# A change to a kernel

A Trainium2 kernel in raw Bass for eight cores. Each change is traced through the code before it is run; then its result is given, and at the end why.

## The inputs

From the reference program:

~~~python
D_MODEL = 1024
BATCH = 8
SEQ = 2048
DEPTH = 1
MIX_WIDTH = D_MODEL
CONV_WIDTH = MIX_WIDTH // 2
CONV_K = 3
RET_WIDTH = MIX_WIDTH - CONV_WIDTH
RET_HEADS = 4
RET_HEAD_DIM = RET_WIDTH // RET_HEADS
RET_CHUNK = 128
ROPE_BASE = 10000.0
N_IN_COLS = 3 * CONV_WIDTH + 4 * RET_WIDTH
D_FF = -(-8 * D_MODEL // (3 * 256)) * 256
DN_ALPHA = float((2 * DEPTH) ** 0.25)
DN_BETA = float((8 * DEPTH) ** -0.25)
LN_EPS = 1e-5
N_MOD = 6
def setup_inputs(seed: int = 0) -> dict:
    key = jax.random.key(seed)
    ks = jax.random.split(key, 16)
    d = D_MODEL
    f32 = jnp.float32
    x = jax.random.normal(ks[0], (BATCH, SEQ, d), f32)
    c = jax.random.normal(ks[1], (BATCH, d), f32)
    ada_w = jax.random.normal(ks[2], (DEPTH, d, N_MOD * d), f32) * d ** -0.5
    ada_b = jax.random.normal(ks[3], (DEPTH, N_MOD * d), f32) * 0.01
    w_in = jax.random.normal(ks[4], (DEPTH, d, N_IN_COLS), f32) * d ** -0.5
    v_lo = 3 * CONV_WIDTH + 2 * RET_WIDTH
    w_in = w_in.at[:, :, v_lo:v_lo + RET_WIDTH].multiply(DN_BETA)
    conv_w = jax.random.normal(ks[5], (DEPTH, CONV_K, CONV_WIDTH), f32) * CONV_K ** -0.5
    w_out = jax.random.normal(ks[6], (DEPTH, MIX_WIDTH, d), f32) * MIX_WIDTH ** -0.5 * DN_BETA
    ln1_g = 1.0 + 0.01 * jax.random.normal(ks[7], (DEPTH, d), f32)
    ln1_b = 0.01 * jax.random.normal(ks[8], (DEPTH, d), f32)
    w_gate = jax.random.normal(ks[9], (DEPTH, d, D_FF), f32) * d ** -0.5
    w_up = jax.random.normal(ks[10], (DEPTH, d, D_FF), f32) * d ** -0.5
    w_down = jax.random.normal(ks[11], (DEPTH, D_FF, d), f32) * D_FF ** -0.5 * DN_BETA
    ln2_g = 1.0 + 0.01 * jax.random.normal(ks[12], (DEPTH, d), f32)
    ln2_b = 0.01 * jax.random.normal(ks[13], (DEPTH, d), f32)
    return {"x": x, "c": c, "ada_w": ada_w, "ada_b": ada_b, "w_in": w_in,
            "conv_w": conv_w, "w_out": w_out, "ln1_g": ln1_g, "ln1_b": ln1_b,
            "w_gate": w_gate, "w_up": w_up, "w_down": w_down,
            "ln2_g": ln2_g, "ln2_b": ln2_b}
~~~

## The kernel

This version passes the check below. Parts that the changes do not touch are left out, as marked.

~~~python
import contextlib
import numpy as np
import ml_dtypes
import concourse.bass as bass
import concourse.mybir as mybir
from concourse.bass_utils import run_bass_kernel_spmd
F32 = mybir.dt.float32
BF16 = mybir.dt.bfloat16
U8 = mybir.dt.uint8
AF = mybir.ActivationFunctionType
ALU = mybir.AluOpType
D = 1024
NIN = 3584
DFF = 2816
NFC = DFF // 128
FF_GROUPS = [(0, 8), (8, 15), (15, 22)]
ALPHA = float(2.0 ** 0.25)
LN_EPS = 1e-5
HD = 128
L = 128
VEC_COL = {0: 0, 1: 4, 2: 8, 3: 12, 6: 16, 7: 20, 8: 24, 9: 28}
ADA_FIRST = [2, 3, 0, 1]
ADA_LATER = [4, 5, 6, 7, 8, 9, 10, 11]
class Arena:
    def __init__(self, nc, nbytes):
        self.t = nc.alloc_sbuf_tensor("arena", [128, nbytes], U8).ap()
        self.off = 0
        self.nbytes = nbytes
    def alloc(self, shape_free, dtype, at=None):
        n = int(np.prod(shape_free)) * {F32: 4, BF16: 2, U8: 1}[dtype]
        if at is None:
            at = self.off
            self.off += (n + 63) // 64 * 64
        assert at + n <= self.nbytes, ("arena overflow", at, n, self.nbytes)
        ap = self.t[:, at:at + n].bitcast(dtype)
        if len(shape_free) > 1:
            names = " ".join("d%d" % i for i in range(len(shape_free)))
            ap = ap.rearrange("p (%s) -> p %s" % (names, names), **{"d%d" % i: int(v) for i, v in enumerate(shape_free)})
        return ap
def fillers():
    F = {n: [] for n in range(18)}
    def x(n, tb, lo, hi):
        F[n] += [("x", 8 * tb + dc) for dc in range(lo, hi)]
    def conv(n, tb, cc):
        F[n] += [("c1", 4 * tb + cc), ("c2", 4 * tb + cc), ("c3", 4 * tb + cc)]
    def out(n, m):
        F[n] += [("out", m, 0), ("out", m, 1)]
    x(1, 1, 0, 4)
    F[1].append(("ada", 0))
    x(2, 1, 4, 8)
    F[2].append(("ada", 1))
    conv(2, 1, 0)
    conv(3, 1, 1)
    F[3].append(("ada", 2))
    conv(3, 1, 2)
    conv(3, 1, 3)
    x(4, 2, 0, 4)
    F[4].append(("ada", 3))
    x(5, 2, 4, 8)
    F[5].append(("ada", 4))
    conv(6, 2, 0)
    F[6].append(("ada", 5))
    conv(6, 2, 1)
    conv(7, 2, 2)
    F[7].append(("ada", 6))
    conv(7, 2, 3)
    x(8, 3, 0, 4)
    F[8].append(("ada", 7))
    x(9, 3, 4, 8)
    conv(10, 3, 0)
    conv(10, 3, 1)
    conv(11, 3, 2)
    conv(11, 3, 3)
    for n in range(12, 16):
        out(n, 2 * (n - 12))
        out(n, 2 * (n - 12) + 1)
    F[16] += [("h2", g) for g in range(8)]
    out(16, 8)
    F[17] += [("h2", g) for g in range(8, 16)]
    out(17, 9)
    return F
def ffn_order():
    P, loads = [], []
    k = 0
    def gu(gi, fi, b):
        nonlocal k
        P.append(("gu", k, len(loads) - 1, gi, fi, b))
        k += 1
# ... lines 89 to 91 left out
    for fi in range(8):
# ... lines 93 to 97 left out
    for fi in range(8):
# ... lines 99 to 104 left out
    for fi in range(7):
# ... lines 106 to 110 left out
    P.extend(("dn", 1, n) for n in range(16))
    for fi in range(7):
        loads.append((2, fi))
        gu(2, fi, 0)
        P.append(("fold", 15 + fi))
        gu(2, fi, 1)
    for fi in range(7):
        loads.append((2, fi))
        gu(2, fi, 2)
        P.append(("dn", 2, fi))
    P.append(("dn", 2, 7))
    for fi in range(7):
        loads.append((2, fi))
        gu(2, fi, 3)
        if fi in (1, 3, 5):
            P.append(("dn", 2, 8 + fi // 2))
    P.extend(("dn", 2, n) for n in range(11, 16))
    return P, loads
def build(S):
    NT = S // 128
    NB = S // 512
    assert S == 2048
    nc = bass.Bass("TRN2", target_bir_lowering=False)
    def din(name, shape, dt=F32):
        return nc.dram_tensor(name, list(shape), dt, kind="ExternalInput").ap()
    x_d = din("x", [S, D])
    c_d = din("c_l", [128, 8])
    adaw_d = din("ada_w", [D, 6 * D])
    adabT_d = din("ada_bT", [128, 48])
# ... lines 140 to 157 left out
    out_d = nc.dram_tensor("out", [S, D], F32, kind="ExternalOutput").ap()
    adaw_v = adaw_d.rearrange("(kc p) n -> p kc n", p=128)
    win_v = win_d.rearrange("(kc p) n -> p kc n", p=128)
    wg_v = wg_d.rearrange("(kc p) n -> p kc n", p=128)
    wu_v = wu_d.rearrange("(kc p) n -> p kc n", p=128)
    A = Arena(nc, 207 * 1024)
    def ln_bufs():
        return [dict(bn6=A.alloc([2, 6], F32), mv=A.alloc([2], F32), ve=A.alloc([1], F32),
                     rstd=A.alloc([1], F32), nmr=A.alloc([1], F32)) for i in range(2)]
# ... lines 167 to 183 left out
    l2 = ln_bufs()
    LN0 = A.off
    lng = A.alloc([D], F32)
    lnb = A.alloc([D], F32)
# ... lines 188 to 197 left out
    X0 = A.off
    xblk = A.alloc([4, D], F32)
    H0 = A.off
# ... lines 201 to 205 left out
    wgu = [A.alloc([2, 8, 128], BF16) for i in range(3)]
    K0 = A.off
# ... lines 208 to 218 left out
    rn = A.alloc([4, 128], F32)
    yret = A.alloc([512], BF16)
    U32 = A.alloc([4, 128], F32)
    U16 = A.alloc([4, 128], BF16)
    bn6 = A.alloc([4, 6], F32)
    mv = A.alloc([4, 2], F32)
    ve = A.alloc([4], F32)
    rstd = A.alloc([4], F32)
    nmr = A.alloc([4], F32)
    K1 = A.off
    R = [A.alloc([D], F32, at=W0 + 4096 * n if n < 14 else K0 + 4096 * (n - 14)) for n in range(NT)]
    h2T = [A.alloc([8, 512], BF16, at=X0 + 8192 * i if i < 2 else K0 + 8192 * (i - 1)) for i in range(NB)]
    xn3 = [A.alloc([D], F32, at=K0 + 24576 + 4096 * i) for i in range(2)]
    wgu.append(A.alloc([2, 8, 128], BF16, at=K0 + 32768))
    NW = 4
    adab = [A.alloc([8, 512], BF16, at=at) for at in (G0, Y0 + 24576, Y0 + 8192, Y0 + 16384)]
    Cs4 = [A.alloc([512], F32, at=Y0 + 8192 + 2048 * i) for i in range(3)] + [Cs]
    yv4 = [A.alloc([512], F32, at=Y0 + 8192 + 6144 + 2048 * i) for i in range(3)] + [yv]
    ub4 = [A.alloc([514], F32, at=at) for at in (Y0 + 20480, RN0, SG1)] + [ubuf]
    ps = [nc.alloc_psum_tensor("ps%d" % i, [128, 512], F32).ap() for i in range(8)]
    psb = [p.bitcast(BF16) for p in ps]
    names = (
        "d_c d_abT d_idf d_idb d_lnT d_gates d_mask d_x d_rope d_wst d_ln "
        "d_xt0 d_xt1 d_wgu0 d_wgu1 d_wgu2 d_wgu3 d_out0 d_out1 d_wd0 d_wd1 "
        "d_ada0 d_ada1 d_ada2 d_ada3 d_win0 d_win1 d_win2 d_win3 d_win4 d_win5 d_win6 "
        "pe_ada pe_x pe_qk pe_vg pe_c1 pe_c2 pe_c3 pe_trqk pe_S pe_r pe_T pe_try pe_out pe_h2 pe_gu pe_dn "
        "act_sc act_h act_v act_sg act_yT act_cs act_qkT act_u16 act_rn act_x1 act_h2 act_si act_x2 "
        "dve_z dve_mod dve_h dve_ada dve_m2 dve_rb dve_nmr dve_yret dve_u dve_pm dve_yv dve_yc dve_bn dve_mv dve_u32a dve_u32 "
        "dve_res dve_bn1 dve_mv1 dve_nmr1 dve_lng dve_lnb dve_a dve_dn dve_bn2 dve_mv2 dve_nmr2 dve_lng2 "
        "pl_c pl_ve pl_rstd pl_qk pl_wout pl_ve1 pl_rstd1 pl_wd pl_ve2 pl_rstd2 pl_lnb2"
    ).split()
    with contextlib.ExitStack() as st:
        s = {k: st.enter_context(nc.semaphore(k)) for k in names}
        d_ada = [s["d_ada%d" % i] for i in range(4)]
        d_win = [s["d_win%d" % i] for i in range(7)]
        d_xt = [s["d_xt%d" % i] for i in range(2)]
        d_wgu = [s["d_wgu%d" % i] for i in range(NW)]
        d_wd = [s["d_wd%d" % i] for i in range(2)]
        d_out = [s["d_out%d" % i] for i in range(2)]
        block = st.enter_context(nc.Block())
        FILL = fillers()
        ITEMS = [it for n in range(NT + 2) for it in FILL[n]]
        POS = {it: i for i, it in enumerate(ITEMS)}
        def ring(it):
            return (4, 7)[POS[it] % 2]
        P, LOADS = ffn_order()
        GU = [p[2:] for p in P if p[0] == "gu"]
        AUX = {p: i for i, p in enumerate(q for q in P if q[0] in ("out", "h2", "dn"))}
        AUXL = list(AUX)
        load_last = [max(k for k in range(len(GU)) if GU[k][0] == i) for i in range(len(LOADS))]
        load_first = [min(k for k in range(len(GU)) if GU[k][0] == i) for i in range(len(LOADS))]
        a_done = {(gi, b): max(k for k in range(len(GU)) if GU[k][1] == gi and GU[k][3] == b) + 1 for gi in range(3) for b in range(4)}
        def pair(p):
            return 4 if AUX[p] % 2 == 0 else 6
        @block.tensor
        def _(e):
            def mod_columns(slot, bk, col):
                for j in range(4):
                    for kc in range(8):
                        ins = e.matmul(ps[bk][:, col + j:col + j + 1], lhsT=adab[slot][:, kc, j * 128:(j + 1) * 128],
                                       rhs=sc_bf[:, kc:kc + 1], start=(kc == 0), stop=(kc == 7))
                ins.then_inc(s["pe_ada"], 1)
            def x_group(dc, bk):
                for t in range(4):
                    ins = e.transpose(ps[bk][:, t * 128:(t + 1) * 128], xblk[:, t, dc * 128:(dc + 1) * 128], identf)
                ins.then_inc(s["pe_x"], 1)
            def proj_conv(j, i, bk):
                tb, cc = divmod(i, 4)
                for kc in range(8):
                    ins = e.matmul(ps[bk], lhsT=win[:, j, kc, cc * 128:(cc + 1) * 128], rhs=hT[tb % 2][:, kc, :],
                                   start=(kc == 0), stop=(kc == 7))
                return ins
            def proj_tok(n, j0):
                tb, t = divmod(n, 4)
                for kc in range(8):
                    for j in (j0, j0 + 1):
                        ins = e.matmul(ps[j], lhsT=hT[tb % 2][:, kc, t * 128:(t + 1) * 128], rhs=win[:, 3 + j, kc, :],
                                       start=(kc == 0), stop=(kc == 7))
                return ins
# ... lines 298 to 319 left out
            def ring_free(i):
# ... lines 321 to 331 left out
                if it[0] == "out":
                    e.wait_ge(s["dve_res"], 2 * it[1] + it[2] + 1)
                if it[0] == "h2":
                    e.wait_ge(s["act_h2"], it[1] + 1)
            def out_half(m, half, bk):
                tb, t = divmod(m, 4)
                for kc in range(8):
                    ins = e.matmul(ps[bk], lhsT=yT[:, tb, kc, t * 128:(t + 1) * 128], rhs=wout[:, kc, half * 512:(half + 1) * 512],
                                   start=(kc == 0), stop=(kc == 7))
                ins.then_inc(s["pe_out"], 1)
            def h2_group(g, bk):
                tb, dc = divmod(g, 8)
                for t in range(4):
                    ins = e.transpose(ps[bk][:, t * 128:(t + 1) * 128], R[tb * 4 + t][:, dc * 128:(dc + 1) * 128], identf)
                ins.then_inc(s["pe_h2"], 1)
# ... lines 347 to 427 left out
                if 1 <= n <= NT:
                    if n >= 2:
                        e.wait_ge(s["act_yT"], n - 1)
                        e.wait_ge(s["act_u16"], n - 1)
                    for h in range(4):
                        o = ps[6][:, h * 128:(h + 1) * 128]
                        ins = e.matmul(o, lhsT=Pm[:, h, :], rhs=v_[:, h * 128:(h + 1) * 128], start=True, stop=(n == 1))
                        if n > 1:
                            ins = e.matmul(o, lhsT=qkT[:, h, :], rhs=U16[:, h, :], start=False, stop=True)
                    ins.then_inc(s["pe_r"], 1)
            def gate_up(k):
                li, gi, fi, b = GU[k]
                w, pb = li % NW, 2 * (k % 2)
                e.wait_ge(d_wgu[w], 32 * (li // NW + 1))
                if gi == 0:
                    e.wait_ge(s["act_h2"], 8 * (b + 1))
                if k == 1:
                    e.wait_ge(s["act_sg"], NT)
                if k >= 2:
                    e.wait_ge(s["dve_a"], k - 1)
                for gu in range(2):
                    for kc in range(8):
                        ins = e.matmul(ps[pb + gu], lhsT=wgu[w][:, gu, kc, :], rhs=h2T[b][:, kc, :], start=(kc == 0), stop=(kc == 7))
                    ins.then_inc(s["pe_gu"], 1)
            def pair_free(a):
                if a == 0:
# ... lines 454 to 458 left out
                if p[0] == "out":
                    e.wait_ge(s["dve_res"], 2 * p[1] + 2)
                if p[0] == "h2":
                    e.wait_ge(s["act_h2"], 8 * p[1] + 2 * p[2] + 2)
                if p[0] == "dn":
                    e.wait_ge(s["dve_dn"], 2 * NT * p[1] + 2 * p[2] + 2)
            def down(gi, n, pb):
                tb, t = divmod(n, 4)
                ng = FF_GROUPS[gi][1] - FF_GROUPS[gi][0]
                e.wait_ge(s["dve_a"], a_done[gi, tb])
                e.wait_ge(s["pl_wd"], FF_GROUPS[gi][1])
                for half in range(2):
                    for fi in range(ng):
                        ins = e.matmul(ps[pb + half], lhsT=aT[:, tb, fi, t * 128:(t + 1) * 128],
                                       rhs=wd_s[:, fi, half * 512:(half + 1) * 512], start=(fi == 0), stop=(fi == ng - 1))
                    ins.then_inc(s["pe_dn"], 1)
# ... lines 475 to 490 left out
        def _(e):
            e.wait_ge(s["d_c"], 16)
            e.activation(out=sc_bf, in_=c_s, func=AF.Silu).then_inc(s["act_sc"], 1)
            e.activation(out=sc_bc, in_=c_s.unsqueeze(2).to_broadcast([128, 8, 128]), func=AF.Silu).then_inc(s["act_sc"], 1)
            def h_evac(g, bk):
                tb, dc = divmod(g, 8)
                e.wait_ge(s["pe_x"], g + 1)
                e.activation(out=hT[tb % 2][:, dc, :], in_=ps[bk], func=AF.Identity,
                             bias=modT[:, dc:dc + 1], scale=modT[:, 8 + dc:9 + dc]).then_inc(s["act_h"], 1)
            e.wait_ge(s["dve_mod"], 2)
            for dc in range(4):
                h_evac(dc, dc + 1)
            for cc in range(4):
                e.wait_ge(s["pe_c1"], cc + 1)
                e.activation(out=Cs4[cc], in_=ps[cc], func=AF.Copy).then_inc(s["act_cs"], 1)
            def x1_norm(m):
                B = l1[m % 2]
                e.wait_ge(s["dve_nmr1"], m + 1)
                e.activation(out=R[m], in_=R[m], func=AF.Identity, bias=B["nmr"][:, 0:1],
                             scale=B["rstd"][:, 0:1]).then_inc(s["act_x1"], 1)
            def h2_evac(g, bk):
                tb, dc = divmod(g, 8)
                e.wait_ge(s["pe_h2"], g + 1)
                e.activation(out=h2T[tb][:, dc, :], in_=ps[bk], func=AF.Identity,
                             bias=mod2[:, 8 + dc:9 + dc], scale=mod2[:, dc:dc + 1]).then_inc(s["act_h2"], 1)
            def fill(it):
                if it[0] == "x":
                    h_evac(it[1], ring(it))
                elif it[0] == "c1":
                    e.wait_ge(s["pe_c1"], it[1] + 1)
                    e.wait_ge(s["dve_u"], it[1])
                    e.activation(out=Cs, in_=ps[ring(it)], func=AF.Copy).then_inc(s["act_cs"], 1)
                elif it[0] == "out" and it[2] == 1 and it[1] > 0:
                    x1_norm(it[1] - 1)
# ... lines 525 to 528 left out
            for n in range(NT + 2):
                if 1 <= n <= NT:
                    e.wait_ge(s["pe_trqk"], n)
                    e.activation(out=qkT.rearrange("p a b -> p (a b)"), in_=psb[5], func=AF.Copy).then_inc(s["act_qkT"], 1)
                if n >= 2:
                    e.wait_ge(s["dve_nmr"], n - 1)
                    e.wait_ge(s["dve_yret"], n - 2)
                    for h in range(4):
                        e.activation(out=rn[:, h, :], in_=ps[6][:, h * 128:(h + 1) * 128], func=AF.Identity,
                                     bias=nmr[:, h:h + 1], scale=rstd[:, h:h + 1]).then_inc(s["act_rn"], 1)
                if n < NT:
                    e.wait_ge(s["pe_vg"], n + 1)
                    e.activation(out=v_tm[n % 2], in_=ps[2], func=AF.Copy).then_inc(s["act_v"], 1)
                    if n >= 2:
                        e.wait_ge(s["dve_yret"], n - 1)
                    e.activation(out=sg[n % 2], in_=ps[3], func=AF.Silu).then_inc(s["act_sg"], 1)
                for it in FILL[n][:-1]:
                    fill(it)
                if n >= 2:
                    tb, t = divmod(n - 2, 4)
                    e.wait_ge(s["pe_try"], n - 1)
                    e.activation(out=yT[:, tb, 4:8, t * 128:(t + 1) * 128],
                                 in_=psb[6][:, 0:512].rearrange("p (h i) -> p h i", h=4), func=AF.Copy).then_inc(s["act_yT"], 1)
                for it in FILL[n][-1:]:
                    fill(it)
                if 1 <= n < NT:
                    e.wait_ge(s["dve_u32"], n)
                    e.wait_ge(s["pe_r"], n)
                    e.activation(out=U16, in_=U32, func=AF.Copy).then_inc(s["act_u16"], 1)
            def silu(k):
                e.wait_ge(s["pe_gu"], 2 * k + 1)
                if k >= 4:
                    e.wait_ge(s["dve_a"], k - 3)
                e.activation(out=sgate[k % 4], in_=ps[2 * (k % 2)], func=AF.Silu).then_inc(s["act_si"], 1)
            def x2_norm(n):
                B = l2[n % 2]
                e.wait_ge(s["dve_nmr2"], n + 1)
                if n >= 2:
                    e.wait_ge(d_out[n % 2], 16 * (n // 2))
                e.activation(out=xn3[n % 2], in_=R[n], func=AF.Identity, bias=B["nmr"][:, 0:1],
                             scale=B["rstd"][:, 0:1]).then_inc(s["act_x2"], 1)
            for p in P:
                if p[0] == "gu":
                    silu(p[1])
                elif p[0] == "out":
                    x1_norm(p[1] - 1)
                elif p[0] == "norm":
                    x1_norm(p[1])
                elif p[0] == "h2":
                    h2_evac(8 * p[1] + 2 * p[2], pair(p))
                    h2_evac(8 * p[1] + 2 * p[2] + 1, pair(p) + 1)
                elif p[0] == "dn" and p[1] == 2 and p[2] > 0:
                    x2_norm(p[2] - 1)
            x2_norm(NT - 1)
        @block.vector
        def _(e):
            e.memset(U32, 0.0)
            e.memset(halo, 0.0).then_inc(s["dve_z"], 1)
            def mod_add(blk, src, done):
                col = VEC_COL[blk]
                if blk in (8, 9):
                    e.scalar_tensor_tensor(out=modT[:, col:col + 4], in0=src, scalar=1.0, in1=abT[:, 4 * blk:4 * blk + 4],
                                           op0=ALU.add, op1=ALU.add).then_inc(done, 1)
                else:
                    e.tensor_tensor(out=modT[:, col:col + 4], in0=src, in1=abT[:, 4 * blk:4 * blk + 4], op=ALU.add).then_inc(done, 1)
            e.wait_ge(s["d_abT"], 16)
            e.wait_ge(s["pe_ada"], 4)
            e.tensor_tensor(out=modT[:, 0:8], in0=ps[0][:, 0:8], in1=abT[:, 0:8], op=ALU.add).then_inc(s["dve_mod"], 1)
            e.scalar_tensor_tensor(out=modT[:, 8:16], in0=ps[0][:, 8:16], scalar=1.0, in1=abT[:, 8:16],
                                   op0=ALU.add, op1=ALU.add).then_inc(s["dve_mod"], 1)
            for cc in range(4):
                ins = e.memset(ub4[cc][:, 0:2], 0.0)
            ins.then_inc(s["dve_z"], 1)
            e.wait_ge(s["dve_mod"], 2)
            for dc in range(4, 8):
                e.wait_ge(s["pe_x"], dc + 1)
                e.tensor_scalar(out=hT[0][:, dc, :], in0=ps[(dc + 1) % 8], scalar1=modT[:, 8 + dc:9 + dc],
                                scalar2=modT[:, dc:dc + 1], op0=ALU.mult, op1=ALU.add).then_inc(s["dve_h"], 1)
            def conv_u(i, bk, C, u):
                e.wait_ge(s["act_cs"], i + 1)
                e.wait_ge(s["pe_c2"], i + 1)
                e.tensor_tensor(out=u[:, 2:514], in0=ps[bk], in1=C, op=ALU.mult).then_inc(s["dve_u"], 1)
            def conv_taps(i, u, y):
                cc = i % 4
                e.wait_ge(s["dve_u"], i + 1)
                e.tensor_scalar(out=y, in0=u[:, 2:514], scalar1=convw[:, cc, 2:3], scalar2=None, op0=ALU.mult).then_inc(s["dve_yv"], 1)
                e.wait_ge(s["dve_yv"], 3 * i + 1)
                e.scalar_tensor_tensor(out=y, in0=u[:, 1:513], scalar=convw[:, cc, 1:2], in1=y,
                                       op0=ALU.mult, op1=ALU.add).then_inc(s["dve_yv"], 1)
                e.tensor_copy(out=halo[:, cc, :], in_=u[:, 512:514])
                e.wait_ge(s["dve_yv"], 3 * i + 2)
                e.scalar_tensor_tensor(out=y, in0=u[:, 0:512], scalar=convw[:, cc, 0:1], in1=y,
                                       op0=ALU.mult, op1=ALU.add).then_inc(s["dve_yv"], 1)
            def conv_out(i, bk, y):
                tb, cc = divmod(i, 4)
                e.wait_ge(s["pe_c3"], i + 1)
                e.wait_ge(s["dve_yv"], 3 * i + 3)
                e.tensor_tensor(out=yT[:, tb, cc, :], in0=ps[bk], in1=y, op=ALU.mult).then_inc(s["dve_yc"], 1)
            e.wait_ge(s["d_mask"], 48)
            e.wait_ge(s["dve_z"], 2)
# ... lines 629 to 633 left out
            def stats(src, B, bn, mvs, n):
                for half in range(2):
                    ins = e.bn_stats(out=B["bn6"][:, half, :], in_=src[:, half * 512:(half + 1) * 512])
                ins.then_inc(bn, 1)
                e.wait_ge(bn, n + 1)
                e.bn_aggr(out=B["mv"], in_=B["bn6"].rearrange("p a b -> p (a b)")).then_inc(mvs, 1)
            def shift_row(n, B, rstds, done):
                e.wait_ge(rstds, n + 1)
                e.scalar_tensor_tensor(out=B["nmr"], in0=B["mv"][:, 0:1], scalar=-1.0, in1=B["rstd"], op0=ALU.mult,
                                       op1=ALU.mult).then_inc(done, 1)
            def residual(m, half, bk):
                hs = slice(half * 512, (half + 1) * 512)
                if half == 0:
                    e.wait_ge(d_xt[m % 2], 16 * (m // 2 + 1))
                e.wait_ge(s["pe_out"], 2 * m + half + 1)
                e.scalar_tensor_tensor(out=R[m][:, hs], in0=xt[m % 2][:, hs], scalar=ALPHA, in1=ps[bk],
                                       op0=ALU.mult, op1=ALU.add).then_inc(s["dve_res"], 1)
            def row_stats1(m):
                e.wait_ge(s["dve_res"], 2 * m + 2)
                stats(R[m], l1[m % 2], s["dve_bn1"], s["dve_mv1"], m)
                if m > 0:
                    shift_row(m - 1, l1[(m - 1) % 2], s["pl_rstd1"], s["dve_nmr1"])
# ... lines 656 to 687 left out
            for n in range(NT + 2):
                if n >= 2:
                    e.wait_ge(s["pl_rstd"], n - 1)
                    e.scalar_tensor_tensor(out=nmr, in0=mv[:, :, 0], scalar=-1.0, in1=rstd, op0=ALU.mult,
                                           op1=ALU.mult).then_inc(s["dve_nmr"], 1)
                if n < NT:
                    e.wait_ge(s["pe_qk"], n + 1)
                    e.wait_ge(s["d_rope"], 16 * (n + 1))
                    for qi, (c0, s0) in enumerate(((0, 256), (768, 1024))):
# ... lines 697 to 701 left out
                        e.tensor_tensor(out=rA[qi], in0=src, in1=ctab, op=ALU.mult)
                        e.tensor_tensor(out=rB[qi], in0=src[:, :, ::-1, :], in1=stab, op=ALU.mult).then_inc(s["dve_rb"], 1)
                if n >= 2:
                    e.wait_ge(s["act_rn"], 4 * (n - 1))
                    e.wait_ge(s["pe_try"], n - 2)
                    e.tensor_tensor(out=yret, in0=rn.rearrange("p a b -> p (a b)"), in1=sg[n % 2],
                                    op=ALU.mult).then_inc(s["dve_yret"], 1)
                if 1 <= n <= NT:
                    e.wait_ge(s["pe_S"], n)
                    e.tensor_tensor(out=Pm, in0=ps[5].rearrange("p (h i) -> p h i", h=4),
                                    in1=maskT.unsqueeze(1).to_broadcast([128, 4, 128]), op=ALU.mult).then_inc(s["dve_pm"], 1)
                for it in FILL[n][:-1]:
                    fill(it)
                if 1 <= n < NT:
                    e.wait_ge(s["pe_T"], n)
                    if n > 1:
                        e.wait_ge(s["act_u16"], n - 1)
                    e.tensor_tensor(out=U32, in0=ps[5].rearrange("p (h i) -> p h i", h=4), in1=U32, op=ALU.add).then_inc(s["dve_u32a"], 1)
                    e.wait_ge(s["dve_u32a"], n)
                    e.tensor_tensor(out=U32, in0=U32, in1=gL4.unsqueeze(2).to_broadcast([128, 4, 128]), op=ALU.mult).then_inc(s["dve_u32"], 1)
                for it in FILL[n][-1:]:
                    fill(it)
# ... lines 724 to 732 left out
            def glu(k):
                li, gi, fi, b = GU[k]
                e.wait_ge(s["pe_gu"], 2 * k + 2)
                e.wait_ge(s["act_si"], k + 1)
                e.tensor_tensor(out=aT[:, b, fi, :], in0=ps[2 * (k % 2) + 1], in1=sgate[k % 4], op=ALU.mult).then_inc(s["dve_a"], 1)
            def affine_x1(n):
                if n == 0:
                    e.wait_ge(s["d_ln"], 32)
                e.wait_ge(s["pe_h2"], 8 * (n // 4 + 1))
                e.tensor_tensor(out=R[n], in0=R[n], in1=lng, op=ALU.mult).then_inc(s["dve_lng"], 1)
                e.wait_ge(s["dve_lng"], n + 1)
                e.tensor_tensor(out=R[n], in0=R[n], in1=lnb, op=ALU.add).then_inc(s["dve_lnb"], 1)
            def down_add(gi, n, pb):
                for half in range(2):
                    hs = slice(half * 512, (half + 1) * 512)
                    e.wait_ge(s["pe_dn"], 2 * NT * gi + 2 * n + half + 1)
                    if gi == 0:
                        e.wait_ge(s["dve_lnb"], n + 1)
                        e.scalar_tensor_tensor(out=R[n][:, hs], in0=R[n][:, hs], scalar=ALPHA, in1=ps[pb + half],
                                               op0=ALU.mult, op1=ALU.add).then_inc(s["dve_dn"], 1)
                    else:
                        e.wait_ge(s["dve_dn"], 2 * NT * (gi - 1) + 2 * n + half + 1)
                        e.tensor_tensor(out=R[n][:, hs], in0=ps[pb + half], in1=R[n][:, hs], op=ALU.add).then_inc(s["dve_dn"], 1)
            def affine_x2(n):
                e.wait_ge(s["act_x2"], n + 1)
                if n == 0:
                    e.wait_ge(s["d_ln"], 64)
                e.tensor_tensor(out=xn3[n % 2], in0=xn3[n % 2], in1=lng, op=ALU.mult).then_inc(s["dve_lng2"], 1)
            for p in P:
                if p[0] == "gu":
                    glu(p[1])
                elif p[0] == "out":
                    residual(p[1], 0, pair(p))
                    residual(p[1], 1, pair(p) + 1)
                    row_stats1(p[1])
                elif p[0] == "norm":
                    shift_row(p[1], l1[p[1] % 2], s["pl_rstd1"], s["dve_nmr1"])
                elif p[0] == "aff":
                    affine_x1(p[1])
                elif p[0] == "dn":
                    n = p[2]
                    down_add(p[1], n, pair(p))
                    if p[1] == 2:
                        e.wait_ge(s["dve_dn"], 2 * NT * 2 + 2 * n + 2)
                        stats(R[n], l2[n % 2], s["dve_bn2"], s["dve_mv2"], n)
                        if n > 0:
                            shift_row(n - 1, l2[(n - 1) % 2], s["pl_rstd2"], s["dve_nmr2"])
                        if n > 1:
                            affine_x2(n - 2)
            shift_row(NT - 1, l2[(NT - 1) % 2], s["pl_rstd2"], s["dve_nmr2"])
            affine_x2(NT - 2)
            affine_x2(NT - 1)
        @block.gpsimd
        def _(e):
            def ada_load(slot, blk):
                e.dma_start(out=adab[slot], in_=adaw_v[:, :, blk * 512:(blk + 1) * 512]).then_inc(d_ada[slot], 16)
            for i, blk in enumerate(ADA_FIRST):
                ada_load(i, blk)
            for j in range(7):
                e.dma_start(out=win[:, j, :, :], in_=win_v[:, :, j * 512:(j + 1) * 512]).then_inc(d_win[j], 16)
            e.memset(mhalf, -0.5).then_inc(s["pl_c"], 1)
            for j in range(2):
                e.wait_ge(s["pe_ada"], 4)
                ada_load(j, ADA_LATER[j])
            e.wait_ge(s["pl_c"], 1)
            def rstd_row(n, B, mvs, ves, rstds, normed):
                e.wait_ge(mvs, n + 1)
                if n >= 2:
                    e.wait_ge(normed, n - 1)
                e.tensor_scalar(out=B["ve"], in0=B["mv"][:, 1:2], scalar1=LN_EPS, scalar2=None, op0=ALU.add).then_inc(ves, 1)
                e.wait_ge(ves, n + 1)
                e.tensor_tensor(out=B["rstd"], in0=B["ve"], in1=mhalf[:, 0:1], op=ALU.pow).then_inc(rstds, 1)
            def wgu_load(i):
                gi, fi = LOADS[i]
                fc = FF_GROUPS[gi][0] + fi
                if i == NW - 1:
                    e.wait_ge(s["act_yT"], NT)
                if i >= NW:
                    e.wait_ge(s["pe_gu"], 2 * (load_last[i - NW] + 1))
                e.dma_start(out=wgu[i % NW][:, 0, :, :], in_=wg_v[:, :, fc * 128:(fc + 1) * 128]).then_inc(d_wgu[i % NW], 16)
                e.dma_start(out=wgu[i % NW][:, 1, :, :], in_=wu_v[:, :, fc * 128:(fc + 1) * 128]).then_inc(d_wgu[i % NW], 16)
            for n in range(NT + 2):
                if n >= 2:
                    e.wait_ge(s["dve_mv"], n - 1)
                    e.tensor_scalar(out=ve, in0=mv[:, :, 1], scalar1=LN_EPS, scalar2=None, op0=ALU.add).then_inc(s["pl_ve"], 1)
                    e.wait_ge(s["pl_ve"], n - 1)
                    e.wait_ge(s["act_rn"], 4 * (n - 2))
                    e.tensor_tensor(out=rstd, in0=ve, in1=mhalf, op=ALU.pow).then_inc(s["pl_rstd"], 1)
                if n < NT:
                    for qi in range(2):
                        e.wait_ge(s["dve_rb"], 2 * n + qi + 1)
                        e.tensor_tensor(out=qk_tm[n % 2][:, qi * 512:(qi + 1) * 512], in0=rA[qi].rearrange("p a b c -> p (a b c)"),
                                        in1=rB[qi].rearrange("p a b c -> p (a b c)"), op=ALU.add).then_inc(s["pl_qk"], 1)
                if 2 <= n < 8:
                    e.wait_ge(s["pe_ada"], 4 + n - 1)
                    ada_load(n % 2, ADA_LATER[n])
                if 5 <= n < 13:
                    kc = n - 5
                    e.wait_ge(s["d_wst"], 16 * (kc + 1))
                    e.wait_ge(s["dve_ada"], 2)
                    e.tensor_tensor(out=wout[:, kc, :], in0=wstage, in1=G_m, op=ALU.mult).then_inc(s["pl_wout"], 1)
                if n == 13:
                    for i in range(NW - 1):
                        wgu_load(i)
                for it in FILL[n]:
                    if it[0] == "out" and it[2] == 1:
                        rstd_row(it[1], l1[it[1] % 2], s["dve_mv1"], s["pl_ve1"], s["pl_rstd1"], s["act_x1"])
            def fold_down(fc):
                e.wait_ge(d_wd[fc % 2], 16 * (fc // 2 + 1))
                if fc == 0:
                    e.wait_ge(s["pe_out"], 2 * NT)
                    e.wait_ge(s["dve_ada"], 8)
                if fc in (8, 15):
                    e.wait_ge(s["pe_dn"], 2 * NT * (1 if fc == 8 else 2))
                gi = 0 if fc < 8 else 1 if fc < 15 else 2
                e.tensor_tensor(out=wd_s[:, fc - FF_GROUPS[gi][0], :], in0=wst3[fc % 2], in1=G_f, op=ALU.mult).then_inc(s["pl_wd"], 1)
            def affine_x2(n):
                e.wait_ge(s["dve_lng2"], n + 1)
                e.tensor_tensor(out=xn3[n % 2], in0=xn3[n % 2], in1=lnb, op=ALU.add).then_inc(s["pl_lnb2"], 1)
            for p in P:
                if p[0] == "gu":
                    li = p[2]
                    if load_first[li] == p[1] and NW - 1 <= li + 2 < len(LOADS):
                        wgu_load(li + 2)
                elif p[0] == "out":
                    rstd_row(p[1], l1[p[1] % 2], s["dve_mv1"], s["pl_ve1"], s["pl_rstd1"], s["act_x1"])
                elif p[0] == "fold":
                    fold_down(p[1])
                elif p[0] == "dn" and p[1] == 2:
                    n = p[2]
                    rstd_row(n, l2[n % 2], s["dve_mv2"], s["pl_ve2"], s["pl_rstd2"], s["act_x2"])
                    if n >= 2:
                        affine_x2(n - 2)
            affine_x2(NT - 2)
            affine_x2(NT - 1)
        @block.sync
        def _(e):
            def x_load(tb):
                for t in range(4):
                    n = tb * 4 + t
                    e.dma_start(out=xblk[:, t, :], in_=x_d[n * 128:(n + 1) * 128, :]).then_inc(s["d_x"], 16)
            def xt_load(m):
                if m >= 2:
                    e.wait_ge(s["dve_res"], 2 * (m - 1))
                e.dma_start(out=xt[m % 2], in_=x_d[m * 128:(m + 1) * 128, :]).then_inc(d_xt[m % 2], 16)
            e.dma_start(out=c_s, in_=c_d).then_inc(s["d_c"], 16)
            e.dma_start(out=identf, in_=identf_d).then_inc(s["d_idf"], 16)
# ... lines 880 to 890 left out
            for n in range(NT):
# ... lines 892 to 910 left out
                if n == 13:
                    e.wait_ge(s["pl_wout"], 8)
                    e.wait_ge(s["dve_yc"], NT)
                    e.dma_start(out=lng, in_=ln1g_d.partition_broadcast(128)[:, 0, :]).then_inc(s["d_ln"], 16)
                    e.dma_start(out=lnb, in_=ln1b_d.partition_broadcast(128)[:, 0, :]).then_inc(s["d_ln"], 16)
                if n >= 12:
                    xt_load(2 * (n - 12) + 2)
                    xt_load(2 * (n - 12) + 3)
            for m in range(10, NT):
                xt_load(m)
            e.wait_ge(s["dve_res"], 2 * NT)
            for fc in range(NFC):
                if fc >= 2:
                    e.wait_ge(s["pl_wd"], fc - 1)
                e.dma_start(out=wst3[fc % 2], in_=wd_d[fc * 128:(fc + 1) * 128, :]).then_inc(d_wd[fc % 2], 16)
                if fc == 10:
                    e.wait_ge(s["dve_lnb"], NT)
                    e.dma_start(out=lng, in_=ln2g_d.partition_broadcast(128)[:, 0, :]).then_inc(s["d_ln"], 16)
                    e.dma_start(out=lnb, in_=ln2b_d.partition_broadcast(128)[:, 0, :]).then_inc(s["d_ln"], 16)
            for n in range(NT):
                e.wait_ge(s["pl_lnb2"], n + 1)
                e.dma_start(out=out_d[n * 128:(n + 1) * 128, :], in_=xn3[n % 2]).then_inc(d_out[n % 2], 16)
            for i in range(2):
                e.wait_ge(d_out[i], 16 * (NT // 2))
    return nc
def _constants(S):
    NT = S // 128
    ident_f = np.eye(128, dtype=np.float32)
    ident_b = np.eye(128, dtype=np.float32).astype(ml_dtypes.bfloat16)
    j = np.arange(128)[:, None]
    i = np.arange(128)[None, :]
    maskT = (i >= j).astype(np.float32)
    h = np.arange(4, dtype=np.float64)
    log_g = np.log1p(-(2.0 ** (-5.0 - h)))
    gL = np.exp(log_g * L)
    gL4 = np.broadcast_to(gL[None, :], (128, 4)).astype(np.float32).copy()
    inv_freq = (10000.0 ** (-np.arange(0, HD, 2, dtype=np.float32) / np.float32(HD))).astype(np.float32)
    pos = np.arange(S, dtype=np.float32)
    ang = (pos[:, None] * inv_freq[None, :]).astype(np.float32)
    cos = np.cos(ang.astype(np.float64))
    sin = np.sin(ang.astype(np.float64))
    ii = (np.arange(S) % L).astype(np.float64)
    dq = np.exp(log_g[None, :] * ii[:, None])
    dk = np.exp(-log_g[None, :] * ii[:, None]) * (HD ** -0.5)
    rope = np.zeros((S, 1536), np.float64)
    cq = dq[:, :, None] * cos[:, None, :]
    sq = dq[:, :, None] * sin[:, None, :]
    ck = dk[:, :, None] * cos[:, None, :]
    sk = dk[:, :, None] * sin[:, None, :]
    rope[:, 0:256] = cq.reshape(S, 256)
    rope[:, 256:768] = np.stack([-sq, sq], axis=2).reshape(S, 512)
    rope[:, 768:1024] = ck.reshape(S, 256)
    rope[:, 1024:1536] = np.stack([-sk, sk], axis=2).reshape(S, 512)
    rope = rope.astype(np.float32).reshape(NT, 128, 1536)
    return dict(ident_f=ident_f, ident_b=ident_b, maskT=maskT, gL4=gL4, rope=rope)
_NC_CACHE = {}
def make_in_maps(S, x, c, ada_w, ada_b, w_in, conv_w, w_out, ln1_g, ln1_b, w_gate, w_up, w_down, ln2_g, ln2_b):
    B = x.shape[0]
# ... lines 969 to 986 left out
def kernel(x, c, ada_w, ada_b, w_in, conv_w, w_out, ln1_g, ln1_b, w_gate, w_up, w_down, ln2_g, ln2_b):
    x = np.asarray(x)
    B, S, _ = x.shape
    in_maps = make_in_maps(S, x, c, ada_w, ada_b, w_in, conv_w, w_out, ln1_g, ln1_b, w_gate, w_up, w_down, ln2_g, ln2_b)
    if S not in _NC_CACHE:
        _NC_CACHE[S] = build(S)
    nc = _NC_CACHE[S]
    res = run_bass_kernel_spmd(nc, in_maps, core_ids=list(range(B)))
    return np.stack([np.asarray(r["out"], dtype=np.float32) for r in res.results], axis=0)
~~~

## The check

Each version is built for the chip and then run in the instruction-level simulator with its race detector on. The run must end, and the outputs must be finite and agree with the reference within bounds. A version can fail by a data race, a semaphore race, a deadlock, NaN or inf, wrong values, a read of memory that it has not written, or a refusal by the build. The simulator fills memory that was never written with NaN and refuses most reads of bytes that still belong to an earlier tile.

## Change 1, to the kernel above

~~~diff
--- before.py
+++ after.py
@@ -120,11 +120,11 @@
         P.append(("dn", 2, fi))
     P.append(("dn", 2, 7))
     for fi in range(7):
-        loads.append((2, fi))
-        gu(2, fi, 3)
-        if fi in (1, 3, 5):
+        P.append(("gu", k, len(loads) - 7 + fi, 2, fi, 3))
+        k += 1
+        if fi % 2 == 0:
             P.append(("dn", 2, 8 + fi // 2))
-    P.extend(("dn", 2, n) for n in range(11, 16))
+    P.extend(("dn", 2, n) for n in range(12, 16))
     return P, loads
 def build(S):
     NT = S // 128
@@ -228,9 +228,10 @@
     K1 = A.off
     R = [A.alloc([D], F32, at=W0 + 4096 * n if n < 14 else K0 + 4096 * (n - 14)) for n in range(NT)]
     h2T = [A.alloc([8, 512], BF16, at=X0 + 8192 * i if i < 2 else K0 + 8192 * (i - 1)) for i in range(NB)]
-    xn3 = [A.alloc([D], F32, at=K0 + 24576 + 4096 * i) for i in range(2)]
+    xn3 = [A.alloc([D], F32, at=at) for at in (K0 + 24576, K0 + 28672, H0, H0 + 4096)]
     wgu.append(A.alloc([2, 8, 128], BF16, at=K0 + 32768))
     NW = 4
+    wgu += [A.alloc([2, 8, 128], BF16, at=X0 + 4096 * i) for i in range(3)]
     adab = [A.alloc([8, 512], BF16, at=at) for at in (G0, Y0 + 24576, Y0 + 8192, Y0 + 16384)]
     Cs4 = [A.alloc([512], F32, at=Y0 + 8192 + 2048 * i) for i in range(3)] + [Cs]
     yv4 = [A.alloc([512], F32, at=Y0 + 8192 + 6144 + 2048 * i) for i in range(3)] + [yv]
@@ -239,12 +240,12 @@
     psb = [p.bitcast(BF16) for p in ps]
     names = (
         "d_c d_abT d_idf d_idb d_lnT d_gates d_mask d_x d_rope d_wst d_ln "
-        "d_xt0 d_xt1 d_wgu0 d_wgu1 d_wgu2 d_wgu3 d_out0 d_out1 d_wd0 d_wd1 "
+        "d_xt0 d_xt1 d_wgu0 d_wgu1 d_wgu2 d_wgu3 d_wgu4 d_wgu5 d_wgu6 d_out0 d_out1 d_out2 d_out3 d_wd0 d_wd1 "
         "d_ada0 d_ada1 d_ada2 d_ada3 d_win0 d_win1 d_win2 d_win3 d_win4 d_win5 d_win6 "
         "pe_ada pe_x pe_qk pe_vg pe_c1 pe_c2 pe_c3 pe_trqk pe_S pe_r pe_T pe_try pe_out pe_h2 pe_gu pe_dn "
         "act_sc act_h act_v act_sg act_yT act_cs act_qkT act_u16 act_rn act_x1 act_h2 act_si act_x2 "
         "dve_z dve_mod dve_h dve_ada dve_m2 dve_rb dve_nmr dve_yret dve_u dve_pm dve_yv dve_yc dve_bn dve_mv dve_u32a dve_u32 "
-        "dve_res dve_bn1 dve_mv1 dve_nmr1 dve_lng dve_lnb dve_a dve_dn dve_bn2 dve_mv2 dve_nmr2 dve_lng2 "
+        "dve_res dve_bn1 dve_mv1 dve_nmr1 dve_lng dve_lnb dve_a dve_dn dve_bn2 dve_mv2 dve_lng2 dve_last "
         "pl_c pl_ve pl_rstd pl_qk pl_wout pl_ve1 pl_rstd1 pl_wd pl_ve2 pl_rstd2 pl_lnb2"
     ).split()
     with contextlib.ExitStack() as st:
@@ -252,9 +253,9 @@
         d_ada = [s["d_ada%d" % i] for i in range(4)]
         d_win = [s["d_win%d" % i] for i in range(7)]
         d_xt = [s["d_xt%d" % i] for i in range(2)]
-        d_wgu = [s["d_wgu%d" % i] for i in range(NW)]
+        d_wgu = [s["d_wgu%d" % i] for i in range(NW + 3)]
         d_wd = [s["d_wd%d" % i] for i in range(2)]
-        d_out = [s["d_out%d" % i] for i in range(2)]
+        d_out = [s["d_out%d" % i] for i in range(4)]
         block = st.enter_context(nc.Block())
         FILL = fillers()
         ITEMS = [it for n in range(NT + 2) for it in FILL[n]]
@@ -268,6 +269,10 @@
         load_last = [max(k for k in range(len(GU)) if GU[k][0] == i) for i in range(len(LOADS))]
         load_first = [min(k for k in range(len(GU)) if GU[k][0] == i) for i in range(len(LOADS))]
         a_done = {(gi, b): max(k for k in range(len(GU)) if GU[k][1] == gi and GU[k][3] == b) + 1 for gi in range(3) for b in range(4)}
+        def wslot(li):
+            return li % NW if li < len(LOADS) - 3 else NW + li - (len(LOADS) - 3)
+        def wcount(li):
+            return 32 * (li // NW + 1 if li < len(LOADS) - 3 else 1)
         def pair(p):
             return 4 if AUX[p] % 2 == 0 else 6
         @block.tensor
@@ -437,8 +442,8 @@
                     ins.then_inc(s["pe_r"], 1)
             def gate_up(k):
                 li, gi, fi, b = GU[k]
-                w, pb = li % NW, 2 * (k % 2)
-                e.wait_ge(d_wgu[w], 32 * (li // NW + 1))
+                w, pb = wslot(li), 2 * (k % 2)
+                e.wait_ge(d_wgu[w], wcount(li))
                 if gi == 0:
                     e.wait_ge(s["act_h2"], 8 * (b + 1))
                 if k == 1:
@@ -561,12 +566,9 @@
                     e.wait_ge(s["dve_a"], k - 3)
                 e.activation(out=sgate[k % 4], in_=ps[2 * (k % 2)], func=AF.Silu).then_inc(s["act_si"], 1)
             def x2_norm(n):
-                B = l2[n % 2]
-                e.wait_ge(s["dve_nmr2"], n + 1)
-                if n >= 2:
-                    e.wait_ge(d_out[n % 2], 16 * (n // 2))
-                e.activation(out=xn3[n % 2], in_=R[n], func=AF.Identity, bias=B["nmr"][:, 0:1],
-                             scale=B["rstd"][:, 0:1]).then_inc(s["act_x2"], 1)
+                e.wait_ge(s["dve_lng2"], n + 1)
+                e.wait_ge(s["pl_rstd2"], n + 1)
+                e.activation(out=xn3[n % 4], in_=xn3[n % 4], func=AF.Copy, scale=l2[n % 2]["rstd"][:, 0:1]).then_inc(s["act_x2"], 1)
             for p in P:
                 if p[0] == "gu":
                     silu(p[1])
@@ -577,9 +579,8 @@
                 elif p[0] == "h2":
                     h2_evac(8 * p[1] + 2 * p[2], pair(p))
                     h2_evac(8 * p[1] + 2 * p[2] + 1, pair(p) + 1)
-                elif p[0] == "dn" and p[1] == 2 and p[2] > 0:
-                    x2_norm(p[2] - 1)
-            x2_norm(NT - 1)
+                elif p[0] == "dn" and p[1] == 2 and p[2] < NT - 1:
+                    x2_norm(p[2])
         @block.vector
         def _(e):
             e.memset(U32, 0.0)
@@ -753,11 +754,15 @@
                     else:
                         e.wait_ge(s["dve_dn"], 2 * NT * (gi - 1) + 2 * n + half + 1)
                         e.tensor_tensor(out=R[n][:, hs], in0=ps[pb + half], in1=R[n][:, hs], op=ALU.add).then_inc(s["dve_dn"], 1)
-            def affine_x2(n):
-                e.wait_ge(s["act_x2"], n + 1)
+            def center_x2(n):
+                e.wait_ge(s["dve_mv2"], n + 1)
                 if n == 0:
                     e.wait_ge(s["d_ln"], 64)
-                e.tensor_tensor(out=xn3[n % 2], in0=xn3[n % 2], in1=lng, op=ALU.mult).then_inc(s["dve_lng2"], 1)
+                    e.wait_ge(s["pl_wd"], NFC)
+                if n >= 4:
+                    e.wait_ge(d_out[n % 4], 16 * (n // 4))
+                e.scalar_tensor_tensor(out=xn3[n % 4], in0=R[n], scalar=l2[n % 2]["mv"][:, 0:1], in1=lng, op0=ALU.subtract,
+                                       op1=ALU.mult).then_inc(s["dve_lng2"], 1)
             for p in P:
                 if p[0] == "gu":
                     glu(p[1])
@@ -774,14 +779,16 @@
                     down_add(p[1], n, pair(p))
                     if p[1] == 2:
                         e.wait_ge(s["dve_dn"], 2 * NT * 2 + 2 * n + 2)
+                        if n >= 2:
+                            e.wait_ge(s["pl_ve2"], n - 1)
                         stats(R[n], l2[n % 2], s["dve_bn2"], s["dve_mv2"], n)
-                        if n > 0:
-                            shift_row(n - 1, l2[(n - 1) % 2], s["pl_rstd2"], s["dve_nmr2"])
-                        if n > 1:
-                            affine_x2(n - 2)
-            shift_row(NT - 1, l2[(NT - 1) % 2], s["pl_rstd2"], s["dve_nmr2"])
-            affine_x2(NT - 2)
-            affine_x2(NT - 1)
+                        center_x2(n)
+            e.wait_ge(s["pl_rstd2"], NT)
+            e.wait_ge(s["dve_lng2"], NT)
+            for half in range(2):
+                xh = xn3[(NT - 1) % 4][:, half * 512:(half + 1) * 512]
+                e.scalar_tensor_tensor(out=xh, in0=xh, scalar=l2[(NT - 1) % 2]["rstd"][:, 0:1], in1=lnb[:, half * 512:(half + 1) * 512],
+                                       op0=ALU.mult, op1=ALU.add).then_inc(s["dve_last"], 1)
         @block.gpsimd
         def _(e):
             def ada_load(slot, blk):
@@ -807,10 +814,13 @@
                 fc = FF_GROUPS[gi][0] + fi
                 if i == NW - 1:
                     e.wait_ge(s["act_yT"], NT)
-                if i >= NW:
+                w = wslot(i)
+                if w < NW and i >= NW:
                     e.wait_ge(s["pe_gu"], 2 * (load_last[i - NW] + 1))
-                e.dma_start(out=wgu[i % NW][:, 0, :, :], in_=wg_v[:, :, fc * 128:(fc + 1) * 128]).then_inc(d_wgu[i % NW], 16)
-                e.dma_start(out=wgu[i % NW][:, 1, :, :], in_=wu_v[:, :, fc * 128:(fc + 1) * 128]).then_inc(d_wgu[i % NW], 16)
+                if w >= NW:
+                    e.wait_ge(s["pe_gu"], 2 * a_done[2, 1])
+                e.dma_start(out=wgu[w][:, 0, :, :], in_=wg_v[:, :, fc * 128:(fc + 1) * 128]).then_inc(d_wgu[w], 16)
+                e.dma_start(out=wgu[w][:, 1, :, :], in_=wu_v[:, :, fc * 128:(fc + 1) * 128]).then_inc(d_wgu[w], 16)
             for n in range(NT + 2):
                 if n >= 2:
                     e.wait_ge(s["dve_mv"], n - 1)
@@ -847,13 +857,13 @@
                 gi = 0 if fc < 8 else 1 if fc < 15 else 2
                 e.tensor_tensor(out=wd_s[:, fc - FF_GROUPS[gi][0], :], in0=wst3[fc % 2], in1=G_f, op=ALU.mult).then_inc(s["pl_wd"], 1)
             def affine_x2(n):
-                e.wait_ge(s["dve_lng2"], n + 1)
-                e.tensor_tensor(out=xn3[n % 2], in0=xn3[n % 2], in1=lnb, op=ALU.add).then_inc(s["pl_lnb2"], 1)
+                e.wait_ge(s["act_x2"], n + 1)
+                e.tensor_tensor(out=xn3[n % 4], in0=xn3[n % 4], in1=lnb, op=ALU.add).then_inc(s["pl_lnb2"], 1)
             for p in P:
                 if p[0] == "gu":
                     li = p[2]
-                    if load_first[li] == p[1] and NW - 1 <= li + 2 < len(LOADS):
-                        wgu_load(li + 2)
+                    if load_first[li] == p[1] and NW - 1 <= li + 3 < len(LOADS):
+                        wgu_load(li + 3)
                 elif p[0] == "out":
                     rstd_row(p[1], l1[p[1] % 2], s["dve_mv1"], s["pl_ve1"], s["pl_rstd1"], s["act_x1"])
                 elif p[0] == "fold":
@@ -861,10 +871,8 @@
                 elif p[0] == "dn" and p[1] == 2:
                     n = p[2]
                     rstd_row(n, l2[n % 2], s["dve_mv2"], s["pl_ve2"], s["pl_rstd2"], s["act_x2"])
-                    if n >= 2:
-                        affine_x2(n - 2)
-            affine_x2(NT - 2)
-            affine_x2(NT - 1)
+                    if n >= 1:
+                        affine_x2(n - 1)
         @block.sync
         def _(e):
             def x_load(tb):
@@ -927,11 +935,16 @@
                     e.wait_ge(s["dve_lnb"], NT)
                     e.dma_start(out=lng, in_=ln2g_d.partition_broadcast(128)[:, 0, :]).then_inc(s["d_ln"], 16)
                     e.dma_start(out=lnb, in_=ln2b_d.partition_broadcast(128)[:, 0, :]).then_inc(s["d_ln"], 16)
-            for n in range(NT):
+            for n in range(NT - 1):
                 e.wait_ge(s["pl_lnb2"], n + 1)
-                e.dma_start(out=out_d[n * 128:(n + 1) * 128, :], in_=xn3[n % 2]).then_inc(d_out[n % 2], 16)
-            for i in range(2):
-                e.wait_ge(d_out[i], 16 * (NT // 2))
+                e.dma_start(out=out_d[n * 128:(n + 1) * 128, :], in_=xn3[n % 4]).then_inc(d_out[n % 4], 16)
+            n = NT - 1
+            for half in range(2):
+                hs = slice(half * 512, (half + 1) * 512)
+                e.wait_ge(s["dve_last"], half + 1)
+                e.dma_start(out=out_d[n * 128:(n + 1) * 128, hs], in_=xn3[n % 4][:, hs]).then_inc(d_out[n % 4], 16)
+            for i in range(4):
+                e.wait_ge(d_out[i], 16 * (NT // 4 + (1 if i == n % 4 else 0)))
     return nc
 def _constants(S):
     NT = S // 128
~~~

### Trace

1. Hunks in order.
 - ffn_order: the last pass appends no loads. It uses indices `len(loads) - 7 + fi`, and `dn` 8 to 11 sit at fi 0, 2, 4, 6.
 - Buffers: xn3 grows to four slots (two at H0, H0+4096), and three wgu slots are added at X0, X0+4096, X0+8192.
 - Names: d_wgu4–6, d_out2–3 and dve_last are added; dve_nmr2 goes.
 - `wslot`/`wcount` are added, and gate_up uses them.
 - ACT: x2_norm becomes an in-place Copy scaled by rstd.
 - DVE: center_x2 replaces shift_row and affine_x2; stats gains a pl_ve2 wait; row 15 ends on DVE.
 - Pool: wgu_load uses slots, three loads ahead; affine_x2 waits on act_x2 and runs one row behind.
 - Sync: four out slots, with the last row in halves.

2. Load indices. With N loads in total, the b=2 pass appends N-7 to N-1 as (2,0) to (2,6). The b=3 pass names N-7+fi, so the weights match fi. `k` belongs to ffn_order itself, so `k += 1` there is legal, and the tuple keeps its six fields. The `dn` rows are 0–6, 7, 8–11, then 12–15: all sixteen, each once. Row 12 needs `a_done[2, 3]`, and it follows the last gu.

3. Are all seven weights still resident in the b=3 pass? Loads N-7 to N-4 take four consecutive indices modulo 4, hence four distinct slots; N-3 to N-1 take slots 4, 5, 6. The wgu list has 3+1+3=7 entries. No later load overwrites any of them. The wait for slots 4–6 is `wcount` = 32, from two DMAs of 16 each. For the others, 32*(li//4+1) matches the number of earlier uses of that slot.

4. New slots over h2T. One wgu slot is 2*8*128*2 = 4096 bytes, so the three cover X0 to X0+12288. h2T[0] and h2T[1] cover X0 to X0+16384. Is a gate-up of b=0 or b=1 still reading? Within group 2 they are interleaved and b=1 at fi=6 comes last. `e.wait_ge(s["pe_gu"], 2 * a_done[2, 1])` needs both matmul groups of that k. TensorE matmuls complete in program order by the Trainium skill's TensorE page, so every earlier read has ended. The reuse is ordered.

5. Pool load order. Loads 0, 1, 2 go at n==13; then li=0 issues 3, li=1 issues 4, and li=N-4 issues N-1, so none is missed. Load 4 waits `load_last[0]`. Printed gu calls use `len(loads) - 1`, so load_last[i] precedes load_first[i+1] except for the last seven. Loads N-7 to N-4 wait on N-11 to N-8, whose last uses fall in the first pass over group 2 or earlier. Thus Pool always waits for an item at an earlier place in P. The last three loads trigger at b=2, fi=1, 2, 3, after a_done[2,1], and are needed at fi=4, 5, 6. Lines 475–490, the PE's order over P, are left out. The printed dependence remains backward in P.

6. Load 3 is issued earlier than before. Its guard `e.wait_ge(s["act_yT"], NT)` is intact, and the ACT evacuation behind it follows the last row's norm, gate and transposes. Which of the left-out buffers share K0+32768 is not shown.

7. Row trip n=0. DVE waits dve_dn 66, runs stats, waits dve_mv2 1, d_ln 64 and pl_wd 22, then writes xn3[0] and raises dve_lng2 to 1. Could pl_wd 22 block? Folds 15–21 are in the first pass of group 2, before any `dn` of group 2, so Pool has reached them. d_ln 64 needs dve_lnb 16, and those affine items precede the first group's `dn` adds. Pool makes rstd, ACT waits dve_lng2 1 and pl_rstd2 1, scales, and raises act_x2. At Pool's dn 1, after rstd_row(1), affine_x2(0) waits act_x2 1 and adds lnb, whose load is covered through the d_ln 64 chain.

8. Middle trip n=6. Stats overwrites l2[0] of row 4: does Pool still read mv? `e.wait_ge(s["pl_ve2"], n - 1)` is 5, so row 4's ve has been formed. DVE's own center of row 4 is earlier in its queue, and the wait on `dve_bn2` inside row 6's `stats`, on a later DVE instruction's increment, covers it before `bn_aggr` writes. No cycle arises.

9. Does ACT's earlier x2_norm(n) stall the silus into a cycle? It needs DVE's dn n and Pool's dn n. DVE there needs pe_dn, which needs glu results of earlier items, so it never needs a silu after dn n, unless the unseen PE order runs gate-ups more than two ahead. `dve_a >= k - 1` shows that such an order would already block on a glu behind DVE's dn.

10. Last trip n=15. center waits d_out[3] at 48: rows 3, 7, 11. rstd_row(15) waits act_x2 14; ACT issues 15 in total (rows 0–14). affine_x2 covers 0–14, so pl_lnb2 reaches 15 and sync needs 15. DVE then waits pl_rstd2 16 and dve_lng2 16, and each half raises dve_last. Sync waits 1, then 2. d_out[3] ends at 48+32=80 = 16*(4+1); the others at 64. The two final DMAs share a semaphore, yet the only wait is for the full 80.

11. Values. (R - mean)*lng, times rstd, plus lnb equals the former (R*rstd - mean*rstd)*lng + lnb. `op0=ALU.subtract` gives in0 minus the scalar. Is a Copy with a [128,1] scale legal? The ScalarE page gives ACTIVATE per-partition pointer scales; the Trainium skill says Copy has its own operand handling without detailing it. All operands are fp32 in SBUF.

12. xn3[2], xn3[3] at H0. The other tenants of H0 are in left-out lines 201–205 and around. The added pl_wd 22 wait ends every read of wst3 by Pool; any other tenant cannot be judged. hT's readers ended before the FFN. The semaphore names grow by five to about 105, under the 256 on the core, of which some are reserved. No printed line still uses dve_nmr2.

13. Weighing. No fault was found. The riskiest access is the load into wgu[4] to wgu[6] over h2T[0] and h2T[1], closed by the wait on `2 * a_done[2, 1]`. Remaining doubt lies in the H0 tenants and the Copy operand. The forecast is a pass.

Verdict before the run: it passes the check (chance of passing: 86 in 100).

### Result

The version passed the check. It also gave the right result on a Trainium2 chip.

## Why change 1 passed

A near version failed with a data race:

~~~text
RaceCondition: Single-core race (core 0)
WRITE(arena) without proper synchronization with prior op READ(arena) which is Pool instruction #257, but this WRITE is only synchronized with Pool instructions through #255.
Prior Instruction I-8078 :  PL TensorScalarPtr out=[dt.float32@arena_set+3360:[[52992, 128], [1, 1]]] in=[dt.float32@arena_set+3345:[[52992, 128], [1, 1]], 0.00001] op0=AluOpType.add reverse0=False op1=AluOpType.bypass reverse1=False apply_transpose=False is_tensor_scalar_addr=False is_scalar_tensor_tensor=False is_tensor_tensor_scan=False negate_second_output=False  update:S[pl_ve2]++1
[cut]
~~~

From that version to this one:

~~~diff
--- before.py
+++ after.py
@@ -780,4 +780,6 @@
                     if p[1] == 2:
                         e.wait_ge(s["dve_dn"], 2 * NT * 2 + 2 * n + 2)
+                        if n >= 2:
+                            e.wait_ge(s["pl_ve2"], n - 1)
                         stats(R[n], l2[n % 2], s["dve_bn2"], s["dve_mv2"], n)
                         center_x2(n)
~~~

The riskiest spot is row n's `stats` rewriting `l2[n % 2]["mv"]`, which Pool reads for row n-2 in `rstd_row` (`in0=B["mv"][:, 1:2]`). In the earlier kernel `shift_row(n - 2, ...)` ran before `stats` of row n and waited on `pl_rstd2` at n-1. The Pool `tensor_tensor` that raises `pl_rstd2` comes after the `ve` add, because Pool waits on `ves` between them, so the wait also covered the read of `mv`. The change drops `shift_row` from the second norm, and that cover goes with it. `center_x2` reads the mean straight from `mv`, and after row 0 its waits are on DVE's own `dve_mv2` and, from row 4, on a store four rows back; neither covers Pool's read for row n-2 before `stats` of row n.

The line that restores the order is `e.wait_ge(s["pl_ve2"], n - 1)`. The add for row n-2 is the increment that brings `pl_ve2` to n-1, so the read is complete before `bn_aggr` writes.

The near version lacks just this wait. Its message names the prior read: a Pool add of 0.00001 with `update:S[pl_ve2]++1`, Pool #257, with the write ordered only through #255. The writer's line is cut; the only printed instruction that writes `B["mv"]` is `bn_aggr`. The rule, that a write must be synchronized with an earlier read on another engine, comes from the message.

The trace in hindsight. The forecast was right. Step 8 decided it: for row 6 it found `pl_ve2` at 5, which means row 4's `ve` has been formed. It did not say that the removed `shift_row` had held this order through `pl_rstd2`.

Step 10's "the only wait is for the full 80" holds for the two final stores, but not for the semaphore as a whole: `center_x2` also waits on `d_out[3]` at 16, 32 and 48, for rows 7, 11 and 15. All three are met before the last two stores.

Steps 5, 6, 9 and 12 rested partly on left-out lines: the full order of P, the tenants of K0+32768 and those of H0. The simulator pass settles these doubts, and the legality of the Copy scale, for the simulator. The separate chip run gave the right result.

To carry over. When a change removes an instruction whose wait also kept a two-slot statistics buffer from being rewritten too early, check that the writer still waits for the other engine's read of the row two back.
